# A change to a kernel

A Trainium2 kernel in raw Bass. Each change is traced through the code before it is run; then its result is given, and at the end why.

## The inputs

From the reference program:

~~~python
D_MODEL = 1024
BATCH = 1
SEQ = 512
DEPTH = 1
PLE_DIM = 256
D_MIX = D_MODEL
CONV_WIDTH = D_MIX // 2
CONV_HEADS = 8
POOL_WIDTH = D_MIX - CONV_WIDTH
POOL_WINDOWS = (2, 4, 8, 16)
POOL_GROUP = POOL_WIDTH // len(POOL_WINDOWS)
IN_PROJ_WIDTH = 3 * CONV_WIDTH + POOL_WIDTH
CONV_K = 3
PEER_HEADS = 8
PEER_QDIM = 256
PEER_HALF = PEER_QDIM // 2
N_KEYS = 128
N_EXPERTS = N_KEYS * N_KEYS
PEER_TOPK = 16
TOKEN_BLOCK = 128
EPS = 1e-6
DEPTH_2 = 2
CTX_LEN = 256
GRID_W = 64
N_MIXERS = 3
ROPE_BASE = 10000.0
BLOCK = 128
A_HEADS = 16
A_KV_HEADS = 4
A_GROUP = A_HEADS // A_KV_HEADS
A_HEAD_DIM = D_MODEL // A_HEADS
A_WIDTH = A_HEADS * A_HEAD_DIM
A_KV_WIDTH = A_KV_HEADS * A_HEAD_DIM
A_IN = 2 * A_WIDTH + 2 * A_KV_WIDTH
WINDOW = 128
B_HEADS = 16
B_NOPE = 64
B_ROPE = 32
B_V = 64
B_Q_LORA = D_MODEL // 2
B_KV_LORA = D_MODEL // 4
B_WIDTH = B_HEADS * B_V
B_IN = B_Q_LORA + B_KV_LORA + B_ROPE + B_WIDTH
C_INNER = 2 * D_MODEL
C_HEAD_DIM = 64
C_HEADS = C_INNER // C_HEAD_DIM
def setup_inputs(seed=0):
    out = dict(first_inputs(seed))
    for name, value in second_inputs(seed + 1).items():
        if name != "x":
            out[name + "_2"] = value
    return out
def setup_inputs(seed=0):
    import zlib
    import numpy as np
    out = dict(_drawn_inputs(seed))
    spreads = {}
    factors = {'g_ple': 7.696,
     'ctx_2': 3.675,
     'ada_b_2': 7.697,
     'norm_g_2': 8.0,
     'a_sink_2': 8.0,
     'b_q_norm_2': 8.0,
     'b_w_uq_2': 3.58,
     'b_kv_norm_2': 8.0}
    for name, (base, spread) in spreads.items():
        noise = np.random.default_rng([zlib.crc32(name.encode()), seed]).standard_normal(out[name].shape)
        drawn = base * np.exp(spread * noise) if base else spread * noise
        out[name] = __import__('jax').numpy.asarray(drawn.astype(out[name].dtype))
    for name, factor in factors.items():
        out[name] = (out[name] * factor).astype(out[name].dtype)
    return out
~~~

## The kernel

This version passes the check below. Parts that the changes do not touch are left out, as marked.

~~~python
import math
from collections import Counter
import numpy as np
import concourse.bass as bass
from concourse import mybir
from concourse.alu_op_type import AluOpType as ALU
F32 = mybir.dt.float32
F32R = mybir.dt.float32r
U32 = mybir.dt.uint32
AF = mybir.ActivationFunctionType
AX = mybir.AxisListType
P = 128
T = 512
NT = T // P
C = 256
TC = T + C
D = 1024
KC = D // P
EPS = 1e-6
# ... lines 20 to 39 left out
A_SCALE = 64 ** -0.5
B_SCALE = 96 ** -0.5
WINDOW = 128
MASKED = -1e30
SBUF_AT = 16512
UNITS = dict(w_in=16, w_o=8, w_q=16, up=KEYS, down=KEYS, ple=8, a_k=2, a_v=2, a_gate=8, a_q=8, a_out=8,
             b_kv=2, b_kr=1, b_q=4, b_gate=8, b_out=8)
VECTORS = dict(g_mix=8, g_ffn=8, g_ple=8, g_final=8, conv_w=12, pool_scale=4,
               ada_b=48, norm_g=16, final_g=8, sink=16, q_norm=4, kv_norm=2)
CONSTANTS = dict(ident=P, rot_a=P, rot_b=P, iota=P, mask=3 * P, cos_a=T, sin_a=T, cos_b=T, sin_b=T)
def columns(parts):
    at, out = 0, {}
    for name, n in parts.items():
        out[name] = (at, n)
        at += n
    return out, at
VEC, N_VEC = columns(VECTORS)
CON, N_CON = columns(CONSTANTS)
FIRST, N_UNITS = columns(UNITS)
def unit(name, n=0):
# ... lines 60 to 70 stand in the diff
SQUARES += [(name, c) for name in ("b_ctx", "b_x") for c in (6, 7)]
SQUARES += [("b_ckv_x", 0), ("b_ckv_x", 1), ("b_ckv_ctx", 0), ("b_ckv_ctx", 1)] + [("b_cq", c) for c in range(4)]
SQUARES += [("out", c) for c in range(KC)]
SQUARE_RING = 3
LAG = 3
class Signals:
    def __init__(self, nc, known):
        self.nc, self.known = nc, known
        self.sems, self.count, self.value = {}, Counter(), {}
    def sem(self, name):
        if name not in self.sems:
            self.sems[name] = self.nc.alloc_semaphore(name)
        return self.sems[name]
    def tick(self, name, key, by=1):
        assert (name, key) not in self.value, (name, key)
        self.count[name] += by
        self.value[name, key] = self.count[name]
        return self.sem(name), by
    def at(self, name, key):
        value = self.known[name, key] if self.known else 1
        return self.sem(name), value
def write(nc, d, known):
    s = Signals(nc, known)
    tick, at = s.tick, s.at
    nc.alloc_sbuf_tensor("fence", [P, 92 * T], F32)
# ... lines 96 to 111 left out
    xh, xl = rounded("x_high", 48, KC, T), rounded("x_low", 56, KC, T)
    c_both = rounded("ctx_both", 24, KC, 2 * C)
    ch, cl = c_both[:, :, 0:C], c_both[:, :, C:2 * C]
# ... lines 115 to 122 left out
    rstd = nc.alloc_sbuf_tensor("rstd", [P, T], F32)
# ... lines 124 to 128 left out
    bank = [psum[:, b * T:(b + 1) * T] for b in range(8)]
    def V(name, col=0):
        first = VEC[name][0] + col
        return vec[:, first:first + 1]
# ... lines 133 to 139 left out
    mix = area(24, KC, T)
# ... lines 141 to 175 left out
    sig = [area(46, T), area(47, T)]
    ctx, hc = area(32, KC, C), area(36, KC, C)
# ... lines 178 to 191 left out
    SINK = T + C
# ... lines 193 to 209 left out
    sums = {name: gathered_2 if name in ("final", "b_ctx") else gathered for name in GATHERED}
    inverse = {name: rstd_2 if name in ("a_ctx", "final", "b_ctx", "b_ckv_ctx") else rstd for name in NORMS}
    def square(name, c):
        return squares[SQUARES.index((name, c)) % SQUARE_RING][:, 0:NORMS[name][1]]
    def square_read(name, c):
        if name in GATHERED and c < KC - 1:
            return "gathered", (name, max(c, 1))
        return "norm_sum", (name, c)
    norm_src = {"mix": h, "ffn": h, "ple": h, "final": h, "a_x": h, "b_x": h, "out": h, "a_ctx": ctx, "b_ctx": ctx,
                "b_cq": cq, "b_ckv_x": ckv[:, :, 0:T], "b_ckv_ctx": ckv[:, :, T:TC]}
    norm_dst = norm_src | {"mix": xn, "ffn": xn, "ple": xn, "out": xn, "a_ctx": hc, "b_ctx": hc}
    def normed_at(name, c):
        return xn_a[:, c % 4, :] if name in ("a_x", "b_x") else norm_dst[name][:, c, :]
    def gain_of(name, c):
        of = {"mix": "g_mix", "ffn": "g_ffn", "ple": "g_ple", "final": "g_final", "out": "final_g", "b_cq": "q_norm",
              "b_ckv_x": "kv_norm", "b_ckv_ctx": "kv_norm"}
        if name in of:
            return V(of[name], c)
        if name == "a_x":
# ... lines 229 to 231 left out
    def shift_of(name, c):
        if name in ("mix", "ffn", "ple"):
# ... lines 234 to 236 left out
    def norm_parts(name):
        return (ch, cl) if name.endswith("ctx") else (xh, xl)
# ... lines 239 to 255 left out
        ADA_AT.setdefault(unit(name, n), []).append(len([j for js in ADA_AT.values() for j in js]))
# ... lines 257 to 296 left out
    def tensor(PE):
        PE.wait_ge(*at("filled", "eps"))
        def norm_sums(name):
            chunks, width, b = NORMS[name]
            for c in range(chunks):
                PE.wait_ge(*at("squared", (name, c)))
                PE.matmul(bank[b][:, 0:width], ones[:, :], square(name, c), start=c == 0,
                          stop=c == chunks - 1).then_inc(*tick("norm_sum", (name, c)))
        def gathered_sums(name):
            chunks, width, b = NORMS[name]
            PE.wait_ge(*at("gathered", (name, chunks - 2)))
            PE.matmul(bank[b][:, 0:width], ones[:, :], sums[name][:, 0:width], start=True, stop=False)
            PE.wait_ge(*at("squared", (name, chunks - 1)))
            PE.matmul(bank[b][:, 0:width], ones[:, :], square(name, chunks - 1), start=False, stop=True).then_inc(
                *tick("norm_sum", (name, chunks - 1)))
        def chunk(u, b, k, parts, start, stop):
            w = u % 2
            if parts is not None:
                PE.wait_ge(*at("low", (parts, k)))
            PE.matmul(bank[b], wh[w][:, k, :], xh[:, k, :], start=start, stop=False)
            PE.matmul(bank[b], wh[w][:, k, :], xl[:, k, :], start=False, stop=False)
            last = PE.matmul(bank[b], wl[w][:, k, :], xh[:, k, :], start=False, stop=stop)
            if stop:
                last.then_inc(*tick("unit", u))
        def on_x_pair(u, banks, parts):
            PE.wait_ge(*at("weights", u))
            for i in range(KC + LAG):
                if i < KC:
                    chunk(u, banks[0], i, parts, i == 0, i == KC - 1)
                if i == LAG:
                    PE.wait_ge(*at("weights", u + 1))
                if i >= LAG:
                    chunk(u + 1, banks[1], i - LAG, None, i == LAG, i == KC - 1 + LAG)
        def dense(u, b, rh, rl, n, m, parts, ks, done, order=range(KC)):
            out, w = bank[b][0:m, 0:n], u % 2
            for k in order[:ks]:
                if parts is not None:
                    PE.wait_ge(*at("low", (parts, k)))
# ... lines 335 to 338 left out
        def on_rest(u, b):
            PE.wait_ge(*low_done(u))
            for k in range(KC):
                PE.matmul(bank[b][:, 0:N], wh[u % 2][:, k, :], xh[:, k, PICKED:T], start=k == 0, stop=False)
                PE.matmul(bank[b][:, 0:N], wh[u % 2][:, k, :], xl[:, k, PICKED:T], start=False, stop=False)
                last = PE.matmul(bank[b][:, 0:N], wl[u % 2][:, k, :], xh[:, k, PICKED:T], start=False, stop=k == KC - 1)
            last.then_inc(*tick("unit", u))
        def on_x(u, b, m=P, parts=None, order=range(KC)):
            PE.wait_ge(*low_done(u))
            dense(u, b, xh, xl, T, m, parts, KC, ("unit", u), order)
        def on_context(u, b, m=P, parts=None):
            w = u % 2
            PE.wait_ge(*at("weights", u))
            for k in range(KC):
                if parts is not None:
                    PE.wait_ge(*at("low", (parts, k)))
                if k:
                    PE.matmul(bank[b][0:m, 0:C], wl[w][:, k, 0:m], ch[:, k, :], start=False, stop=False)
                last = PE.matmul(bank[b][0:m, :], wh[w][:, k, 0:m], c_both[:, k, :], start=k == 0, stop=k == KC - 1)
                if k == 0:
                    PE.matmul(bank[b][0:m, 0:C], wl[w][:, k, 0:m], ch[:, k, :], start=False, stop=False)
            last.then_inc(*tick("unit_ctx", u))
        def on_both(u, b, bc, m=P, parts=(None, None)):
            on_context(u, bc, m, parts[1])
            dense(u, b, xh, xl, T, m, parts[0], KC, ("unit", u))
        norm_sums("mix")
        for n in range(16):
            if n == 0:
                on_x_pair(unit("w_in"), (0, 1), "mix")
# ... lines 368 to 385 left out
        gathered_sums("ffn")
        PE.wait_ge(*at("mixed_in", 5))
        on_x_pair(unit("w_q"), (0, 1), "ffn")
# ... lines 389 to 401 left out
        def up_unit(i):
            if i >= 4:
                PE.wait_ge(*at("gelued", i - 4))
            elif i == 0:
                PE.wait_ge(*at("rooted", "ffn"))
# ... lines 407 to 452 left out
            PE.wait_ge(*at("weights", u))
            PE.wait_ge(*at("hidden_low", e))
            for n in range(KC):
                if e == 0 and n < 4:
                    PE.wait_ge(*at("staged", QUADS - 4 + n))
                elif e == 0:
                    PE.wait_ge(*at("gelued", KEYS - 8 + n))
                out = bank[n][:, PICKED:T]
                PE.matmul(out, wh[w][:, n, :], hh[:, r, :], start=e == 0, stop=False)
                PE.matmul(out, wh[w][:, n, :], hl[:, r, :], start=False, stop=False)
                last = PE.matmul(out, wl[w][:, n, :], hh[:, r, :], start=False, stop=e == KEYS - 1)
                if n == KC - 1:
                    last.then_inc(*tick("unit", u))
                if e == KEYS - 1:
                    if n == 0:
                        PE.wait_ge(*at("row_used", len(ROWS) - 1))
                    PE.matmul(bank[n][:, 0:PICKED], row_acc[:, n * P:(n + 1) * P], K("ident"), start=True,
                              stop=True).then_inc(*tick("summed_down", n))
        def embed(n):
# ... lines 472 to 486 stand in the diff
            if n >= 4:
                PE.wait_ge(*at("ple_gated", n - 4))
                embed(n)
        def rope(key, dst, b, rows, rot):
            PE.matmul(bank[b][0:rows, 0:T], rot, dst[0:rows, 0:T], start=True, stop=True).then_inc(
                *tick("rotated", key))
        on_context(unit("a_k"), 0, parts="a_ctx")
        (_, _, b), (_, _, bf) = NORMS["a_x"], NORMS["final"]
        PE.wait_ge(*at("gathered", ("a_x", KC - 2)))
        PE.matmul(bank[b], ones[:, :], sums["a_x"], start=True, stop=False)
        PE.wait_ge(*at("gathered", ("final", KC - 2)))
        PE.matmul(bank[b], ones[:, :], sums["final"], start=False, stop=False)
        PE.matmul(bank[bf], ones[:, :], sums["final"], start=True, stop=False)
        PE.wait_ge(*at("squared", ("a_x", KC - 1)))
        PE.matmul(bank[b], ones[:, :], square("a_x", KC - 1), start=False, stop=False)
        PE.wait_ge(*at("squared", ("final", KC - 1)))
        PE.matmul(bank[b], ones[:, :], square("final", KC - 1), start=False, stop=True).then_inc(
            *tick("norm_sum", ("a_x", KC - 1)))
        PE.matmul(bank[bf], ones[:, :], square("final", KC - 1), start=False, stop=True).then_inc(
            *tick("norm_sum", ("final", KC - 1)))
        PE.wait_ge(*at("ple_gated", 4))
        on_context(unit("a_k", 1), 4)
        PE.wait_ge(*at("sigmoid", 7))
        PE.wait_ge(*at("ple_gated", 7))
        on_x_pair(unit("a_k"), (1, 5), "a_x")
# ... lines 512 to 514 left out
        dense(unit("a_v", 0), 2, xh, xl, T, P, None, KC, ("unit", unit("a_v", 0)))
        PE.wait_ge(*at("rooted", "final"))
# ... lines 517 to 521 left out
        dense(unit("a_v", 1), 0, xh, xl, T, P, None, KC, ("unit", unit("a_v", 1)))
# ... lines 523 to 607 left out
        def a_weigh(i, piece):
# ... lines 609 to 615 left out
            for half in range(2):
# ... lines 617 to 619 left out
                if piece < 2 or piece >= 6:
# ... lines 621 to 624 left out
                    else:
                        last = PE.matmul(bank[6][rows, 0:C], v, far[:, j, T:TC], start=j == 0, stop=j == 1)
# ... lines 627 to 658 left out
        for k in range(KC):
            if k == KC // 2:
                gathered_sums("b_ctx")
# ... lines 662 to 664 left out
        on_context(unit("b_kv"), 1, parts="b_ctx")
        gathered_sums("b_x")
# ... lines 667 to 669 left out
        on_x_pair(unit("b_kv"), (0, 4), "b_x")
        on_both(unit("b_kr"), 2, 3)
        for n in range(4):
# ... lines 673 to 675 left out
            if n == 0:
# ... lines 677 to 679 left out
                norm_sums("b_ckv_x")
            elif n == 1:
                PE.wait_ge(*at("kr_ctx", 1))
                norm_sums("b_ckv_ctx")
        for n in range(KC):
# ... lines 685 to 691 left out
            if n == 0:
                norm_sums("b_cq")
# ... lines 694 to 705 left out
        def project(pair, step):
# ... lines 707 to 718 left out
            elif step == 1:
                PE.wait_ge(*at("k_head", (pair, 0)))
                for k in range(2):
                    last = PE.matmul(bank[7][:, 0:C], wk_v[w][:, k, :], ckv[:, k, T:TC], start=k == 0, stop=k == 1)
# ... lines 723 to 785 left out
        gathered_sums("out")
    def scalar(ACT):
        ACT.wait_ge(*at("filled", "eps"))
        def high_weights(u):
            if u >= N_UNITS:
                return
            ACT.wait_ge(*at(f"slot{u % RING}_loaded", u))
            if u >= 2:
                ACT.wait_ge(*at("unit", u - 2))
            ACT.activation(wh[u % 2], slots[u % RING], AF.Copy).then_inc(*tick("weights_high", u))
        def square_chunk(name, c):
# ... lines 797 to 799 left out
            scale = {"a_x": V("g_final", c), "final": EPS ** 0.5}.get(name, 1.0)
            ACT.activation(square(name, c), norm_src[name][:, c, :], AF.Square, scale=scale).then_inc(
                *tick("squared", (name, c)))
        def root(name):
            chunks, width, b = NORMS[name]
            ACT.wait_ge(*at("norm_sum", (name, chunks - 1)))
            bias = eps[:, 1:2] if name == "a_x" else eps[:, 0:1]
            scale = 1.0 / (EPS * chunks * P) if name == "final" else 1.0 / (chunks * P)
            ACT.activation(inverse[name][:, 0:width], bank[b][:, 0:width], AF.Sqrt, bias=bias, scale=scale).then_inc(
                *tick("rooted", name))
        def highs(name):
            for c in range(NORMS[name][0]):
                high = norm_parts(name)[0][:, c, :]
                ACT.wait_ge(*at("normed", (name, c)))
                if shift_of(name, c) is None:
                    ACT.activation(high, normed_at(name, c), AF.Copy).then_inc(*tick("high", (name, c)))
                else:
                    ACT.activation(high, normed_at(name, c), AF.Identity, bias=shift_of(name, c)).then_inc(
                        *tick("high", (name, c)))
        def load_root_table():
            ACT.activation(small[:, 0, 0:1], eps[:, 0:1], AF.Sqrt)
        def high_part(name, k, src, high):
            ACT.activation(high, src, AF.Copy).then_inc(*tick("high", (name, k)))
        load_root_table()
        for c in range(KC):
            ACT.wait_ge(*at(f"x{c // 2}_loaded", 0))
            square_chunk("mix", c)
        high_weights(unit("w_in"))
        high_weights(unit("w_in", 1))
        ACT.wait_ge(*at("vec_loaded", 0))
        root("mix")
        highs("mix")
        for n in range(16):
            u = unit("w_in", n)
            if n:
                high_weights(u + 1)
# ... lines 836 to 838 left out
            if n % 2 == 0 and n < 12:
                ACT.wait_ge(*at("unit", u))
                ACT.activation(up[:, n, PAD:PAD + T] if n < 4 else z[:, (n - 4) // 2, :], bank[n % 4], AF.Copy).then_inc(
                    *tick(*taken(n)))
            if n % 2 == 0 and 6 <= n <= 12:
                c = (n - 6) // 2
                ACT.wait_ge(*at("z", c))
                ACT.activation(mix[:, c, :], z[:, c, :], AF.Copy, scale=V("conv_w", 4 + c)).then_inc(*tick("conv0", c))
        for g in range(4):
            ACT.wait_ge(*at("pool_sum", g))
            ACT.activation(mix[:, 4 + g, :], bank[4 + g], AF.Copy, scale=V("pool_scale", g)).then_inc(
                *tick("pool_scaled", 3 - g))
        ACT.wait_ge(*at("unit", unit("w_in", 15)))
        for c in MIX_ORDER:
            ACT.wait_ge(*(at("convolved", c) if c < 4 else at("pool_scaled", 7 - c)))
            high_part("mixer", c, mix[:, c, :], xh[:, c, :])
        load_root_table()
        for n in range(8):
            high_weights(unit("w_o", n) + 1)
            if n:
                ACT.wait_ge(*at("mixed_in", n - 1))
                square_chunk("ffn", n - 1)
        ACT.wait_ge(*at("con_loaded", 0))
        ACT.wait_ge(*at("mixed_in", 7))
        square_chunk("ffn", 7)
        high_weights(unit("w_q", 1))
        root("ffn")
        highs("ffn")
        for n in range(16):
            u = unit("w_q", n)
            if n:
                high_weights(u + 1)
            if n % 2 == 0:
                ACT.wait_ge(*at("unit", u))
                ACT.activation(q[:, n, :], bank[n % 4], AF.Copy).then_inc(*tick("q_a", n))
        def one_hots(i):
# ... lines 875 to 878 left out
            for j in range(QUAD):
                t = PICKED + i * QUAD + j
                last = ACT.activation(hot1[:, b * QUAD + j, :], iota, AF.Square, bias=entry[1][:, t:t + 1], scale=-1.0)
            last.then_inc(*tick("distance", i))
            ACT.wait_ge(*at("distance", i))
            ACT.activation(group, group, AF.Relu, bias=ones[:, 0:1], scale=-1.0).then_inc(*tick("hot1_odd", i))
        def up_unit(i):
            u = unit("up", i)
            high_weights(u + 1)
# ... lines 888 to 898 left out
        for half in range(2):
            ACT.wait_ge(*at("x_turned", half))
            ACT.activation(x_rows[0:PICKED, half * T:(half + 1) * T], bank[6 + half][0:PICKED, :], AF.Copy).then_inc(
# ... lines 902 to 917 left out
        def stage_gates(i):
# ... lines 919 to 922 left out
            ACT.activation(stage[half % 2][:, :, where * QUAD:(where + 1) * QUAD],
                           bank[i % 4].rearrange("p (j k) -> p k j", j=QUAD), AF.Copy).then_inc(*tick("staged", i))
# ... lines 925 to 932 left out
        for a in range(3):
            ACT.wait_ge(*at("turned", a))
            ACT.activation(entry[a][:, PICKED:T], bank[a][:, PICKED:T], AF.Copy).then_inc(*tick("entered", a))
# ... lines 936 to 939 left out
                stage_gates(i)
            gelu_rows(("up", n))
            if n in (KEYS - UNDER_ROUTER - 5, KEYS - UNDER_ROUTER - 3):
                for part in (0, 1):
                    ACT.wait_ge(*at(f"g_out{part}", STAGES - 2 + part))
                load_gates((n + UNDER_ROUTER + 5 - KEYS) // 2)
        def hidden_high(e):
            if e >= DOWN_RING:
                ACT.wait_ge(*at("unit", unit("down", e - DOWN_RING)))
            ACT.wait_ge(*at("weighted", e))
            ACT.activation(hh[:, e % DOWN_RING, :], hidden[:, e % HID_RING, :], AF.Copy).then_inc(
                *tick("hidden_high", e))
        hidden_high(0)
        for e in range(KEYS):
            high_weights(unit("down", e) + 1)
            if e + 1 < KEYS:
                hidden_high(e + 1)
            if e % BLOCK == 0 and 0 < e < KEYS - BLOCK:
                load_gates(e // BLOCK + 1)
# ... lines 959 to 970 stand in the diff
            square_chunk("final", c)
        for n in range(KC):
# ... lines 973 to 982 stand in the diff
                    square_chunk("a_ctx", c)
            elif n == 2:
                root("a_ctx")
                square_final(0)
                square_final(1)
            elif n == 3:
                highs("a_ctx")
            if n >= 3:
                square_final(n - 1)
        load_root_table()
        square_final(7)
        high_weights(unit("a_k", 1))
        root("a_x")
        root("final")
        highs("a_x")
        for p in range(2):
            u = unit("a_k", p)
            if p:
                high_weights(u + 1)
            ACT.wait_ge(*at("unit", u))
            ACT.activation(kt[:, p, 0:T], bank[(1, 5)[p]], AF.Copy).then_inc(*tick("kt", p))
        for p in range(2):
            u = unit("a_v", p)
            high_weights(u + 1)
            ACT.wait_ge(*at("unit", u))
            ACT.activation(v_rows[p][:, 0:T], bank[(2, 0)[p]], AF.Copy).then_inc(*tick("v_rows", p))
        def v_evict(p):
            ACT.wait_ge(*at("v_turned", p))
            ACT.activation(vt[:, :, p * P:(p + 1) * P], PT[:, 0:TC].rearrange("p (t v) -> p t v", v=P), AF.Copy).then_inc(
# ... lines 1012 to 1017 left out
        for n in range(KC):
            u = unit("a_gate", n)
            high_weights(u + 1)
# ... lines 1021 to 1026 left out
        for i in range(8):
            u = unit("a_q", i)
            high_weights(u + 1)
# ... lines 1030 to 1032 left out
            ACT.activation(qr[i][:, 0:T], bank[2 * (i % 4)], AF.Copy, scale=A_SCALE).then_inc(*tick("qr", i))
        ACT.activation(mask_r[:, 3 * P:4 * P], K("ident"), AF.Copy)
        ACT.activation(mask_r[:, 0:3 * P], K("mask"), AF.Copy).then_inc(*tick("mask_r", 0))
# ... lines 1036 to 1044 left out
        def a_turn(j):
# ... lines 1046 to 1053 left out
            if near:
                first = tiles[0] * 2 * P + (t + 1) * P
                where = local[:, first:first + near * 2 * P].rearrange("p (n c) -> p n c", c=2 * P)[:, :, 0:P]
                ACT.activation(where, pt[:, 0:near * P].rearrange("p (n c) -> p n c", c=P), AF.Copy)
            there = far[:, :, t * P:(t + 1) * P]
            if near < 3:
                last = ACT.activation(there, pt[:, near * P:(near + 2) * P].rearrange("p (n c) -> p n c", c=P), AF.Copy)
            else:
                ACT.activation(there[:, 0, :], pt[:, 3 * P:4 * P], AF.Copy)
                last = ACT.activation(there[:, 1, :], bank[7][:, half * P:(half + 1) * P], AF.Copy)
# ... lines 1064 to 1075 left out
        for k in range(KC):
            high_part("a_go_x", k, a_go[:, k, 0:T], xh[:, k, :])
        load_root_table()
        for n in range(6):
            high_weights(unit("a_out", n) + 1)
            if n:
                ACT.wait_ge(*at("a_out", n - 1))
                square_chunk("b_ctx", n - 1)
                square_chunk("b_x", n - 1)
        high_weights(unit("a_out", 7))
        ACT.wait_ge(*at("a_out", 5))
        square_chunk("b_ctx", 5)
        square_chunk("b_x", 5)
        for c in (6, 7):
            ACT.wait_ge(*at("a_ctx_out", c))
            square_chunk("b_ctx", c)
        root("b_ctx")
        highs("b_ctx")
        ACT.wait_ge(*at("a_out", 6))
        square_chunk("b_x", 6)
        high_weights(unit("b_kv"))
        ACT.wait_ge(*at("a_out", 7))
        square_chunk("b_x", 7)
        high_weights(unit("b_kv", 1))
        root("b_x")
        highs("b_x")
        for n in range(2):
            u = unit("b_kv", n)
            if n:
                high_weights(u + 1)
            ACT.wait_ge(*at("unit", u))
            ACT.activation(ckv[:, n, 0:T], bank[(0, 4)[n]], AF.Copy).then_inc(*tick("ckv", n))
        u = unit("b_kr")
        high_weights(u + 1)
# ... lines 1110 to 1113 left out
        for i in range(2):
            ACT.activation(kh[0][:, i, 0:T], bank[2], AF.Copy).then_inc(*tick("kr_x", i))
        for n in range(4):
            u = unit("b_q", n)
            high_weights(u + 1)
            ACT.wait_ge(*at("unit", u))
            ACT.activation(cq[:, n, :], bank[B_BANKS[n]], AF.Copy).then_inc(*tick("cq", n))
# ... lines 1121 to 1128 left out
        for n in range(KC):
            u = unit("b_gate", n)
            if n < KC - 1:
                high_weights(u + 1)
# ... lines 1133 to 1143 left out
        for n in range(2 * (TC // P)):
            t, half = divmod(n, 2)
            ACT.wait_ge(*at("v_up", n))
            ACT.activation(vp[:, t, half * T:(half + 1) * T], bank[B_BANKS[n % 8]], AF.Copy).then_inc(*tick("vp", n))
        def project(pair, step):
            k, q = kh[pair % 2], qh[pair % 2]
            if step < 2:
                cols, n = (slice(0, T), T) if step == 0 else (slice(T, TC), C)
# ... lines 1152 to 1154 left out
                ACT.activation(k[0:64, 0, cols], bank[7][0:64, 0:n], AF.Copy)
                ACT.activation(k[64:P, 1, cols], bank[7][64:P, 0:n], AF.Copy).then_inc(*tick("k_head", (pair, step)))
            else:
                i = step - 2
                ACT.wait_ge(*at("q_up", (pair, i)))
                ACT.activation(q[plain_rows[i], i, :], bank[7][plain_rows[i], :], AF.Copy,
                               scale=B_SCALE).then_inc(*tick("qh", (pair, i)))
        def b_exponents(j):
            exponents("b", j, b_prob, 0, TC, j - PROBS)
        def b_turn(j):
# ... lines 1165 to 1168 left out
            ACT.activation(b_probt[t // 2][half][:, :, t % 2 * P:(t % 2 + 1) * P],
                           PT[:, 0:TC].rearrange("p (n c) -> p n c", c=P), AF.Copy).then_inc(*tick("prob_t", ("b", j)))
# ... lines 1171 to 1181 left out
        high_weights(unit("b_out"))
        ACT.wait_ge(*at("b_gated", 7))
        for k in range(KC):
            high_part("b_go", k, b_go[:, k, :], xh[:, k, :])
        load_root_table()
        for n in range(KC):
            high_weights(unit("b_out", n) + 1)
# ... lines 1189 to 1194 left out
    def vector(DVE):
        DVE.wait_ge(*at("vec_loaded", 0))
        def low_weights(u):
            if u >= N_UNITS:
                return
            DVE.wait_ge(*at("weights_high", u))
            DVE.tensor_tensor(wl[u % 2], slots[u % RING], wh[u % 2].bitcast(F32), ALU.subtract).then_inc(
                *tick("weights", u))
        def invert(name):
            one = inverse[name][:, 0:NORMS[name][1]]
            DVE.wait_ge(*at("rooted", name))
            DVE.reciprocal(one, one).then_inc(*tick("rstd", name))
            DVE.wait_ge(*at("rstd", name))
        def normalise_chunk(name, c):
            DVE.scalar_tensor_tensor(normed_at(name, c), norm_src[name][:, c, :], gain_of(name, c),
                                     inverse[name][:, 0:NORMS[name][1]], ALU.mult, ALU.mult).then_inc(
                                         *tick("normed", (name, c)))
        def norm(name):
            def low_part(c):
                high, low = (x[:, c, :] for x in norm_parts(name))
                shift = shift_of(name, c)
                DVE.wait_ge(*at("high", (name, c)))
                DVE.scalar_tensor_tensor(low, normed_at(name, c), 0.0 if shift is None else shift, high.bitcast(F32),
                                         ALU.add, ALU.subtract).then_inc(*tick("low", (name, c)))
            invert(name)
            chunks = NORMS[name][0]
            for c in range(chunks):
                normalise_chunk(name, c)
                if name in SPLIT_NORMS and c:
                    low_part(c - 1)
            if name in SPLIT_NORMS:
                low_part(chunks - 1)
        def low_part(name, k, src, high, low):
            DVE.wait_ge(*at("high", (name, k)))
            DVE.tensor_tensor(low, src, high.bitcast(F32), ALU.subtract).then_inc(*tick("low", (name, k)))
# ... lines 1230 to 1232 left out
        def modulate(u):
            for j in ADA_AT[u]:
                DVE.wait_ge(*at(f"ada{j % ADA_RING}_in", j))
                for i in range(2):
                    if j and i == 0:
                        DVE.wait_ge(*at("ada_used", (j - 1, 0)))
                    DVE.scalar_tensor_tensor(ada_w[j % ADA_RING] if i else spent, ada_w[j % ADA_RING], 1.0,
                                             cond[:, i, :], ALU.mult, ALU.mult,
                                             accum_out=ada_v[:, 2 * j + i:2 * j + i + 1]).then_inc(
                                                 *tick("ada_used", (j, i)))
        low_weights(unit("w_in"))
        low_weights(unit("w_in", 1))
        norm("mix")
        DVE.wait_ge(*at("cond", 0))
        for n in range(16):
            u = unit("w_in", n)
            if n:
                low_weights(u + 1)
# ... lines 1251 to 1254 left out
            elif n % 2 and n < 12:
# ... lines 1256 to 1258 left out
                DVE.tensor_tensor(z[:, c, :], bank[n % 4], z[:, c, :], ALU.mult).then_inc(*tick(*taken(n)))
            elif n >= 8 and n % 2 == 0:
                c = (n - 8) // 2
                y = mix[:, c, :]
                DVE.wait_ge(*at("conv0", c))
                step(("conv1", c), DVE.scalar_tensor_tensor(y[:, 1:T], z[:, c, 0:T - 1], V("conv_w", c), y[:, 1:T],
                                                            ALU.mult, ALU.add))
                DVE.scalar_tensor_tensor(y[:, 0:T - 1], z[:, c, 1:T], V("conv_w", 8 + c), y[:, 0:T - 1],
                                         ALU.mult, ALU.add).then_inc(*tick("conv2", c))
            if n >= 12:
# ... lines 1269 to 1271 left out
                DVE.tensor_tensor(mix[:, c, :], bank[n % 4], mix[:, c, :], ALU.mult).then_inc(*tick(*taken(n)))
        for c in MIX_ORDER:
            if c >= 4:
                DVE.wait_ge(*at("pool_scaled", 7 - c))
            low_part("mixer", c, mix[:, c, :], xh[:, c, :], xl[:, c, :])
        for n in range(8):
            u = unit("w_o", n)
            low_weights(u + 1)
# ... lines 1280 to 1284 left out
        low_weights(unit("w_q", 1))
        norm("ffn")
        for n in range(16):
            u = unit("w_q", n)
            if n:
                low_weights(u + 1)
# ... lines 1291 to 1294 left out
        def finish_gates(job):
# ... lines 1296 to 1300 left out
            DVE.tensor_tensor(gate[:, t, cols].rearrange("p (n k) -> p n k", k=TOPK), e,
                              tot.rearrange("p (t o) -> p t o", o=1).to_broadcast([P, NT, TOPK]), ALU.mult).then_inc(
                                  *tick("gated", job))
            DVE.wait_ge(*at("gated", job))
        def route(job):
# ... lines 1306 to 1355 left out
            DVE.tensor_tensor(ex[job % 2], top, top[:, :, 0:1].to_broadcast([P, NT, TOPK]), ALU.subtract).then_inc(
# ... lines 1357 to 1362 left out
            for i in range(2):
                place = abf[:, i, :, :].rearrange("p t (k o) -> p (t k) o", o=1).to_broadcast([P, NT * TOPK, TOPK])
                step(("eq", job, i), DVE.tensor_tensor(eq, iota16, place, ALU.is_equal))
                for t in range(NT):
                    e = eq[:, t * TOPK:(t + 1) * TOPK, :]
                    last = DVE.tensor_tensor(
                        e, e, indf[:, i, t, :].rearrange("p (o a) -> p o a", o=1).to_broadcast([P, TOPK, TOPK]), ALU.mult)
# ... lines 1370 to 1373 left out
        def use_row(j):
# ... lines 1375 to 1377 left out
            if table == "u":
                if entry == 0:
                    DVE.wait_ge(*at("x_rows", 1))
                DVE.scalar_tensor_tensor(one, one, 1.0, x_rows, ALU.mult, ALU.mult,
# ... lines 1382 to 1384 left out
            if entry % GROUP == 0:
# ... lines 1386 to 1388 left out
                DVE.tensor_tensor(row_w[:, group], row_act[:, group], gate[:, 0, group], ALU.mult).then_inc(
# ... lines 1390 to 1392 left out
            if entry == 0:
                DVE.tensor_scalar(row_acc, one, weight_of, None, ALU.mult).then_inc(*tick("row_used", j))
            else:
                DVE.wait_ge(*at("row_used", ROWS.index(("v", entry - 1))))
                DVE.scalar_tensor_tensor(row_acc, one, weight_of, row_acc, ALU.mult, ALU.add).then_inc(
                    *tick("row_used", j))
        for job in range(JOBS):
            route(job)
            if job == 1:
                step("choice", DVE.scalar_tensor_tensor(choice_f, idx[0][:, 0, :], float(KEYS), idx[1][:, 0, :],
                                                        ALU.mult, ALU.add))
# ... lines 1404 to 1406 left out
        def one_hots(i):
# ... lines 1408 to 1415 left out
            for j in range(QUAD):
                t = first + j
                last = DVE.tensor_scalar(hot0[:, b * QUAD + j, :], iota, entry[0][:, t:t + 1], entry[2][:, t:t + 1],
                                         ALU.is_equal, ALU.mult)
            last.then_inc(*tick("hot0", i))
        DVE.wait_ge(*at("entered", 2))
        for n in range(1, KEYS - UNDER_ROUTER):
            for i in range(quads_before(n - 1), quads_before(n)):
                one_hots(i)
            low_weights(unit("up", UNDER_ROUTER + n) + 1)
            for j in ROWS_AT["up", n]:
                use_row(j)
        def weigh_hidden(e):
            one = hidden[:, e % HID_RING, :].rearrange("p (s t) -> p s t", t=STAGE)
            block = weight[:, e // BLOCK % 2 * STAGES:(e // BLOCK % 2 + 1) * STAGES, :]
            gates = block.rearrange("p s (e t) -> p s e t", t=STAGE)[:, :, e % BLOCK, :]
            DVE.wait_ge(*at(f"hidden{e % HID_RING}_in", e))
            DVE.wait_ge(*at(f"g{e // BLOCK % 2}_in", e // BLOCK))
            DVE.tensor_tensor(one, one, gates, ALU.mult).then_inc(*tick("weighted", e))
        def hidden_low(e):
            DVE.wait_ge(*at("weighted", e))
            DVE.wait_ge(*at("hidden_high", e))
            DVE.tensor_tensor(hl[:, e % DOWN_RING, :], hidden[:, e % HID_RING, :],
                              hh[:, e % DOWN_RING, :].bitcast(F32), ALU.subtract).then_inc(*tick("hidden_low", e))
        weigh_hidden(0)
        hidden_low(0)
        for e in range(KEYS):
            if e + 1 < KEYS:
                weigh_hidden(e + 1)
            low_weights(unit("down", e) + 1)
            if e + 1 < KEYS:
# ... lines 1447 to 1455 stand in the diff
                                         ALU.add))
        ng = vec[:, VEC["norm_g"][0]:VEC["norm_g"][0] + 16].rearrange("p (l c) -> p l c", c=KC)
        for j in range(2):
            for layer in range(2):
                gain = ada[:, layer, 1, :, j]
                DVE.scalar_tensor_tensor(gain, gain, 1.0, ng[:, layer, :], ALU.add, ALU.mult).then_inc(
                    *tick("gains", (j, layer)))
        DVE.wait_ge(*at("gains", (0, 0)))
# ... lines 1464 to 1473 stand in the diff
            DVE.wait_ge(*at("embedded", n))
            DVE.tensor_tensor(sig[n % 2], sig[n % 2], bank[4 + n % 4], ALU.mult).then_inc(*tick("ple_gated", n))
            DVE.wait_ge(*at("ple_gated", n))
            DVE.tensor_tensor(h[:, n, :], h[:, n, :], sig[n % 2], ALU.add).then_inc(*tick("ple_added", n))
            if n == 2:
                norm("a_ctx")
        DVE.wait_ge(*at("ple_added", 7))
        low_weights(unit("a_k", 1))
        norm("a_x")
        def rope(key, dst, b, rows, cos, sin, rotated=None):
            DVE.wait_ge(*at("rotated", rotated or key))
            DVE.tensor_tensor(tmp[rows, 0:T], bank[b][rows, 0:T], sin, ALU.mult).then_inc(*tick("rope_sin", key))
            step(("rope_cos", key), DVE.tensor_tensor(dst[rows, 0:T], dst[rows, 0:T], cos, ALU.mult))
            DVE.tensor_tensor(dst[rows, 0:T], dst[rows, 0:T], tmp[rows, 0:T], ALU.add).then_inc(*tick("roped", key))
            DVE.wait_ge(*at("roped", key))
        def context_sum(u, b, dst, rows=slice(0, P)):
            DVE.wait_ge(*at("unit_ctx", u))
            return DVE.tensor_reduce(dst, bank[b][rows, :].rearrange("p (a c) -> p c a", a=2), AX.X, ALU.add)
        def a_rope(key, dst, b):
            rope(key, dst, b, slice(0, P), K("cos_a"), K("sin_a"))
        for p in range(2):
            context_sum(unit("a_k", p), (0, 4)[p], kt[:, p, T:TC]).then_inc(*tick("kt_ctx", p))
        low_weights(unit("a_v", 0))
        a_rope(("k", 0), kt[:, 0, :], 6)
        low_weights(unit("a_v", 1))
        context_sum(unit("a_v", 0), 7, v_rows[0][:, T:TC]).then_inc(*tick("v_rows_ctx", 0))
        a_rope(("k", 1), kt[:, 1, :], 6)
        low_weights(unit("a_gate"))
        context_sum(unit("a_v", 1), 3, v_rows[1][:, T:TC]).then_inc(*tick("v_rows_ctx", 1))
        invert("final")
        for n in range(KC):
            u = unit("a_gate", n)
            low_weights(u + 1)
            normalise_chunk("final", n)
            context_sum(u, 2 * (n % 4) + 1, a_go[:, n, T:TC]).then_inc(*tick("a_gate_ctx", n))
        for i in range(8):
            u = unit("a_q", i)
            low_weights(u + 1)
# ... lines 1512 to 1515 left out
            DVE.tensor_scalar(qr[i][:, T:TC], qr[i][:, T:TC], A_SCALE, None, ALU.mult).then_inc(*tick("qr_ctx", i))
# ... lines 1517 to 1524 left out
        def normalise(key, j, probs, n):
# ... lines 1526 to 1528 left out
            DVE.tensor_scalar(pr[:, 0:n], pr[:, 0:n], sm[:, 3:4], None, ALU.mult).then_inc(*tick("normed", (key, j)))
# ... lines 1530 to 1535 left out
        def a_gates(i, part):
            chunk = (i % 2) * 4 + i // 2
            where, n = (slice(0, T), T) if part == 0 else (slice(T, TC), C)
            go = a_go[:, chunk, where]
            DVE.wait_ge(*at("weighed", ("a", i, part)))
            DVE.tensor_tensor(go, bank[6][:, 0:n], go, ALU.mult).then_inc(*tick("a_gated", (i, part)))
# ... lines 1542 to 1560 left out
        for k in range(KC):
            low_part("a_go_x", k, a_go[:, k, 0:T], xh[:, k, :], xl[:, k, :])
        def context_out(n, b):
            gain = ada[:, 0, 2, n, 1:2]
            DVE.wait_ge(*at("unit_ctx", unit("a_out", n)))
            step(("a_ctx_out", n), DVE.scalar_tensor_tensor(ctx[:, n, :], bank[b][:, 0:C], gain, ctx[:, n, :],
                                                            ALU.mult, ALU.add))
            DVE.scalar_tensor_tensor(ctx[:, n, :], bank[b][:, C:2 * C], gain, ctx[:, n, :],
                                     ALU.mult, ALU.add).then_inc(*tick("a_ctx_out", n))
        def x_out(n, b):
            DVE.wait_ge(*at("unit", unit("a_out", n)))
            DVE.scalar_tensor_tensor(h[:, n, :], bank[b], ada[:, 0, 2, n, 0:1], h[:, n, :], ALU.mult, ALU.add).then_inc(
                *tick("a_out", n))
        for n in range(6):
            low_weights(unit("a_out", n) + 1)
            context_out(n, 2 * (n % 3) + 1)
            x_out(n, 2 * (n % 3))
        low_weights(unit("a_out", 7))
# ... lines 1579 to 1581 left out
        norm("b_ctx")
        x_out(6, 0)
        low_weights(unit("b_kv"))
        x_out(7, 2)
        low_weights(unit("b_kv", 1))
        DVE.wait_ge(*at("a_out", 7))
        norm("b_x")
        for n in range(2):
            context_sum(unit("b_kv", n), (1, 5)[n], ckv[:, n, T:TC]).then_inc(*tick("ckv_ctx", n))
        low_weights(unit("b_kr"))
        u = unit("b_kr")
        low_weights(u + 1)
        for i in range(2):
            context_sum(u, 3, kh[0][:, i, T:TC]).then_inc(*tick("kr_ctx", i))
        low_weights(unit("b_q", 1))
# ... lines 1597 to 1602 left out
        low_weights(unit("b_q", 2))
        norm("b_ckv_x")
        low_weights(unit("b_q", 3))
        norm("b_ckv_ctx")
        low_weights(unit("b_gate"))
        for n in range(KC - 1):
            low_weights(unit("b_gate", n) + 1)
            if n == 1:
                norm("b_cq")
# ... lines 1612 to 1615 left out
        def b_rope(pair, i):
            DVE.wait_ge(*at("q_up", (pair, i)))
            DVE.scalar_tensor_tensor(qh[pair % 2][rope_rows[i], i, :], bank[7][rope_rows[i], :], B_SCALE,
                                     both_b[rope_rows[i], :], ALU.mult, ALU.mult).then_inc(
                                         *tick("roped", ("qh", pair, i)))
        def b_gates(pair):
            gx = b_go[:, pair, 0:T]
            DVE.wait_ge(*at("weighed", ("b", pair, 1)))
            DVE.tensor_tensor(gx, bank[6], gx, ALU.mult).then_inc(*tick("b_gated", pair))
# ... lines 1625 to 1641 left out
        low_weights(unit("b_out"))
        DVE.wait_ge(*at("b_gated", 7))
        for k in range(KC):
            low_part("b_go", k, b_go[:, k, :], xh[:, k, :], xl[:, k, :])
        for n in range(KC):
            b, u = 2 * (n % 4), unit("b_out", n)
            low_weights(u + 1)
            DVE.wait_ge(*at("unit", u))
            DVE.scalar_tensor_tensor(h[:, n, :], bank[b], ada[:, 1, 2, n, 0:1], h[:, n, :], ALU.mult, ALU.add).then_inc(
                *tick("b_out", n))
        DVE.wait_ge(*at("b_out", 7))
        norm("out")
    def gpsimd(POOL):
# ... lines 1655 to 1657 left out
        def gather(name, c):
            total = sums[name][:, 0:NORMS[name][1]]
            if c == 0:
                return
            if c == 1:
                POOL.wait_ge(*at("squared", (name, 0)))
            else:
                POOL.wait_ge(*at("gathered", (name, c - 1)))
            POOL.wait_ge(*at("squared", (name, c)))
            POOL.tensor_tensor(total, square(name, 0) if c == 1 else total, square(name, c), ALU.add).then_inc(
                *tick("gathered", (name, c)))
# ... lines 1669 to 1672 left out
        for g, w in enumerate(POOL_WINDOWS):
# ... lines 1674 to 1683 left out
            POOL.tensor_tensor(pooled[:, g, :], src[:, lo:lo + T], inv_count[:, g, :], ALU.mult).then_inc(
                *tick("window", (g, "mean")))
            POOL.wait_ge(*at("window", (g, "mean")))
            POOL.tensor_tensor(pooled[:, g, :], pooled[:, g, :], up[:, g, PAD:PAD + T], ALU.subtract).then_inc(
                *tick("pooled", g))
        for c in range(KC - 1):
            gather("ffn", c)
        def fetch_row(j):
            if j >= len(ROWS):
                return
            if j >= ROW_RING:
                POOL.wait_ge(*at("row_used", j - ROW_RING))
            table, entry = ROWS[j]
            POOL.indirect_dma_start(rows[j % ROW_RING], None, d[f"{table}_rows"], bass.IndirectOffsetOnAxis(
                ap=chosen[:, entry:entry + 1].bitcast(U32), axis=0)).then_inc(*tick(f"row{j % ROW_RING}_in", j, 16))
        for i in range(UNDER_ROUTER + 1):
            u = unit("up", i) + 1
            POOL.wait_ge(*at("weights_high", u))
            POOL.tensor_tensor(wl[u % 2], slots[u % RING], wh[u % 2].bitcast(F32), ALU.subtract).then_inc(
                *tick("weights_pool", u))
            if i == JOB_UNIT[2] + 1:
                POOL.wait_ge(*at("chosen", 0))
            if JOB_UNIT[2] + 1 <= i < JOB_UNIT[2] + 1 + ROW_RING:
                fetch_row(i - JOB_UNIT[2] - 1)
            for row in FETCH_AT.get(i, []):
                fetch_row(row + ROW_RING)
        for kind, n in ROW_STEPS[JOBS:]:
# ... lines 1711 to 1716 stand in the diff
            gather("b_ctx", c)
            gather("b_x", c)
        gather("b_ctx", 6)
        gather("b_x", 6)
        for c in range(KC - 1):
            gather("out", c)
    def sync(SP):
        def load_unit(u):
            if RING <= u < N_UNITS:
                SP.wait_ge(*low_done(u - RING))
            if unit("down") <= u < unit("ple"):
                e = u - unit("down")
                SP.dma_start(slots[u % RING].rearrange("p k n -> p (k n)"), d["v_rows"][e * P:(e + 1) * P, :]).then_inc(
                    *tick(f"slot{u % RING}_loaded", u, 16))
            elif u < N_UNITS:
                at_u = u if u < unit("down") else u - KEYS
                SP.dma_start(slots[u % RING], d["stream"][at_u, :, :, :]).then_inc(
                    *tick(f"slot{u % RING}_loaded", u, 16))
        def load(name, key, dst, src):
# ... lines 1736 to 1791 left out
        for u in range(unit("ple") + RING + 1, unit("a_k") + RING + 1):
# ... lines 1793 to 1838 left out
        at = CON[name][0]
# ... lines 1840 to 1857 left out
def kernel(**inputs):
# ... lines 1859 to 1890 left out
    vectors = dict(
        g_mix=column(a["g_mix"]), g_ffn=column(a["g_ffn"]), g_ple=column(a["g_ple"]),
# ... lines 1893 to 1921 left out
~~~

## The check

Each version is built for the chip and then run in the instruction-level simulator with its race detector on. The run must end, and the outputs must be finite and agree with the reference within bounds. A version can fail by a data race, a semaphore race, a deadlock, NaN or inf, wrong values, a read of memory that it has not written, or a refusal by the build. The simulator fills memory that was never written with NaN and refuses most reads of bytes that still belong to an earlier tile.

## Change 1, to the kernel above

~~~diff
--- before.py
+++ after.py
@@ -60,11 +60,11 @@
     return FIRST[name][0] + n
 W_IN = [12, 13, 14, 15, 4, 8, 5, 9, 6, 10, 7, 11, 0, 1, 2, 3]
 MIX_ORDER = [4, 5, 6, 7, 0, 1, 2, 3]
-NORMS = {"mix": (KC, T, 0), "ffn": (KC, T, 4), "ple": (KC, T, 0), "a_ctx": (KC, C, 3), "a_x": (KC, T, 2),
+NORMS = {"mix": (KC, T, 0), "ffn": (KC, T, 4), "ple": (KC, T, 2), "a_ctx": (KC, C, 3), "a_x": (KC, T, 2),
          "final": (KC, T, 3), "b_ctx": (KC, C, 7), "b_x": (KC, T, 6), "b_ckv_x": (2, T, 4), "b_ckv_ctx": (2, C, 3),
          "b_cq": (4, T, 2), "out": (KC, T, 1)}
-SPLIT_NORMS = ("mix", "ffn", "ple", "a_x", "a_ctx", "b_x", "b_ctx")
-GATHERED = ("ffn", "a_x", "final", "b_x", "b_ctx", "out")
+SPLIT_NORMS = ("mix", "ffn", "a_x", "a_ctx", "b_x", "b_ctx")
+GATHERED = ("ffn", "ple", "a_x", "final", "b_x", "b_ctx", "out")
 SQUARES = [(name, c) for name in ("mix", "ffn", "ple", "a_ctx") for c in range(KC)]
 SQUARES += [(name, c) for c in range(KC) for name in ("a_x", "final")]
 SQUARES += [(name, c) for c in range(6) for name in ("b_ctx", "b_x")]
@@ -472,15 +472,14 @@
             for k in range(2):
                 last = PE.matmul(bank[4 + n % 4], ple_w[:, k, n, :], emb[:, k, :], start=k == 0, stop=k == 1)
             last.then_inc(*tick("embedded", n))
-        norm_sums("ple")
+        on_x_pair(unit("ple"), (0, 1), "ple")
+        gathered_sums("ple")
         PE.wait_ge(*at("ple_loaded", 0))
         PE.wait_ge(*at("emb_loaded", 0))
-        PE.wait_ge(*at("peer_added", 7))
         for n in range(4):
             embed(n)
-        on_x_pair(unit("ple"), (0, 1), "ple")
         for n in range(2, KC):
-            PE.wait_ge(*at("sigmoid", n - 2))
+            PE.wait_ge(*at("ple_scaled", n - 2))
             on_x(unit("ple", n), n % 2)
             if n == 2:
                 norm_sums("a_ctx")
@@ -959,12 +958,12 @@
             gelu_rows(("down", e))
             if e == LAST_ROWS:
                 load_root_table()
+        high_weights(unit("ple", 1))
         for c in range(KC):
             ACT.wait_ge(*at("peer_added", c))
+            ACT.activation(xh[:, c, :], h[:, c, :], AF.Copy, scale=V("g_ple", c)).then_inc(*tick("high", ("ple", c)))
             square_chunk("ple", c)
-        high_weights(unit("ple", 1))
         root("ple")
-        highs("ple")
         def square_final(c):
             ACT.wait_ge(*at("ple_added", c))
             square_chunk("a_x", c)
@@ -973,10 +972,8 @@
             u = unit("ple", n)
             if n:
                 high_weights(u + 1)
-            if n >= 2:
-                ACT.wait_ge(*at("ple_added", n - 2))
-            ACT.wait_ge(*at("unit", u))
-            ACT.activation(sig[n % 2], bank[n % 2], AF.Sigmoid).then_inc(*tick("sigmoid", n))
+            ACT.wait_ge(*at("ple_scaled", n))
+            ACT.activation(sig[n % 2], sig[n % 2], AF.Sigmoid).then_inc(*tick("sigmoid", n))
             if n == 1:
                 ACT.wait_ge(*at("ctx_loaded", 0))
                 for c in range(KC):
@@ -1447,9 +1444,18 @@
                 hidden_low(e + 1)
             for j in ROWS_AT["down", e]:
                 use_row(j)
+        def ple_low(c):
+            DVE.wait_ge(*at("high", ("ple", c)))
+            DVE.scalar_tensor_tensor(xl[:, c, :], h[:, c, :], V("g_ple", c), xh[:, c, :].bitcast(F32), ALU.mult,
+                                     ALU.subtract).then_inc(*tick("low", ("ple", c)))
         for n in range(KC):
             DVE.wait_ge(*at("summed_down", n))
             DVE.tensor_tensor(h[:, n, :], bank[n], h[:, n, :], ALU.add).then_inc(*tick("peer_added", n))
+            if n:
+                ple_low(n - 1)
+            if n == 1:
+                low_weights(unit("ple", 1))
+        ple_low(KC - 1)
         DVE.wait_ge(*at("ada_used", (47, 1)))
         biased = ada_v.rearrange("p (a j) -> p a j", j=2)
         step("biased", DVE.tensor_tensor(biased, biased, ada_b.rearrange("p (a o) -> p a o", o=1).to_broadcast([P, 48, 2]),
@@ -1464,10 +1470,12 @@
         first = VEC["g_final"][0]
         step("fin_gain", DVE.tensor_tensor(fin_gain[:, :], ada[:, 0, 1, :, 0], vec[:, first:first + KC], ALU.mult))
         sinks = vec[:, VEC["sink"][0]:VEC["sink"][0] + 16]
-        DVE.wait_ge(*at("peer_added", 7))
-        low_weights(unit("ple", 1))
-        norm("ple")
+        invert("ple")
         for n in range(KC):
+            DVE.wait_ge(*at("unit", unit("ple", n)))
+            if n >= 2:
+                DVE.wait_ge(*at("ple_added", n - 2))
+            DVE.tensor_tensor(sig[n % 2], bank[n % 2], rstd[:, :], ALU.mult).then_inc(*tick("ple_scaled", n))
             if n:
                 low_weights(unit("ple", n) + 1)
             DVE.wait_ge(*at("sigmoid", n))
@@ -1711,6 +1719,8 @@
             for j in ROWS_AT[kind, n]:
                 fetch_row(j + ROW_RING)
         for c in range(KC - 1):
+            gather("ple", c)
+        for c in range(KC - 1):
             gather("a_x", c)
             gather("final", c)
         for c in range(6):
~~~

### Trace

1. Hunks in order.
- `NORMS["ple"]` moves its sum from bank 0 to bank 2. `SPLIT_NORMS` loses "ple" and `GATHERED` gains it, so `sums["ple"]` is `gathered` and `square_read` changes for it.
- PE: `on_x_pair(unit("ple"), (0, 1), "ple")` now comes first, then `gathered_sums("ple")`, then the embeds. The `peer_added 7` wait goes, and `sigmoid n-2` becomes `ple_scaled n-2`.
- ACT before the loop: `high_weights(unit("ple", 1))` moves up, `xh[:, c, :]` is written from `h` scaled by g_ple, and `highs("ple")` goes.
- ACT in the loop: waits `ple_scaled n` in place of `ple_added n-2` and `unit`; the sigmoid runs in place on `sig`.
- DVE after down: `ple_low` writes `xl`, interleaved with `peer_added`; `low_weights(unit("ple", 1))` moves to n == 1.
- DVE before the loop: `invert("ple")` replaces `norm("ple")`; in the loop, a product bank[n % 2] * rstd goes to `sig[n % 2]`, ticking `ple_scaled`.
- POOL: `gather("ple", c)` before a_x and final.

2. Mathematics. The old input was h * g * rstd, where rstd depends on the token, which is the free dimension. It factors out of the matmul, so (W(h*g)) * rstd is the same quantity. The sum through the ones matrix puts the same value on every partition, so `rstd[:, :]` fits the bank's 512 columns. Values hold up.

3. Are the banks free when reused? Bank 0: chunk 0 waits `low ("ple", 0)`, which follows `high 0`, which follows `peer_added 0`, the read of bank 0. Bank 1 starts at i = 3, after low 0 to 3, so `peer_added 1` is done. By i = 7 PE has waited for `low ("ple", 7)`, hence `peer_added 7`. `gathered_sums` on bank 2 and the embeds on banks 4 to 7 come later in that queue. The dropped `peer_added 7` wait is covered by `low ("ple", 7)`.

4. Does the start of the phase make progress? ACT's `high_weights(unit("ple", 1))` needs the unit u-2, the last down unit, which PE ticks without waiting for this phase. DVE n = 0 does `peer_added 0`. At n = 1 it does `peer_added 1`, then `ple_low(0)`, which waits `high 0`; ACT needs only `peer_added 0` and the weights. Then `low_weights(unit("ple", 1))` waits weights that ACT issued before its loop. A middle trip, n = 4, waits `high 3`, which needs `peer_added 3`; the square of chunk 2 in front of it needs no more than earlier ring reads. Last, `ple_low(7)` waits `high 7`. This section runs through.

5. Gather chain. `gather("ple", 0)` returns; c = 1 waits squared 0 and 1; c = 6 ticks `gathered ("ple", 6)`, the key `chunks - 2` that PE waits for. Chunk 7 is added by PE, and `norm_sum ("ple", 7)` is ticked for `root`. The next writer of `gathered` is a_x, whose squares need `ple_added`, which lies behind `rooted "ple"`, so PE's read has finished. The wait lines inside `square_chunk` are left out.

6. `xh` and `xl` are now written while the last `summed_down` matmul may still run. Whether areas 48 to 63 hold anything else then is in left-out lines. Not settled, and not used in the verdict.

7. The `sig` slots. `ple_scaled n` waits `ple_added n-2`, the last reader of that slot; sigmoid n waits `ple_scaled n`; the gating product waits `sigmoid n`. PE overwrites bank n % 2 only after `ple_scaled n-2`, its sole reader. That data flow is ordered.

8. Now the loop's queues, since ACT depends on DVE for every sigmoid. Trip 0: DVE waits `unit 0`, ticks `ple_scaled 0`, waits `sigmoid 0`; ACT answers. Then `embedded 0`, `ple_gated 0`, `ple_added 0`. Trip 1: DVE ticks `ple_scaled 1`, then `low_weights` of unit 2, whose high part ACT issued at the top of its trip 1. ACT does sigmoid 1, then the a_ctx squares. Squares from chunk 3 on need ring reads by PE's `norm_sums("a_ctx")`. PE reaches that after `on_x` of unit 2, which needs `ple_scaled 0` and the weights of unit 2, both present. Trip 1 completes.

9. Trip 2: DVE waits `unit 2` and `ple_added 0`, ticks `ple_scaled 2`, does the weights of unit 3, waits `sigmoid 2`. ACT does sigmoid 2, then `root("a_ctx")` and `square_final(0)`, `square_final(1)`. DVE ends trip 2 with `if n == 2: norm("a_ctx")`.

10. What does `norm("a_ctx")` need? "a_ctx" is still in `SPLIT_NORMS`. `invert` waits `rooted "a_ctx"`, which is available. It then issues `normalise_chunk` 0 and 1 and calls `low_part(0)`, which has `DVE.wait_ge(*at("high", (name, c)))`, that is `high ("a_ctx", 0)`.

11. Who ticks `high ("a_ctx", 0)`? Only `highs("a_ctx")` on ACT, under `elif n == 3`. In trip 3 the lines before it are `high_weights(u + 1)`, then the new `ACT.wait_ge(*at("ple_scaled", n))` with n = 3, then the sigmoid. So ACT cannot reach `highs("a_ctx")` before `ple_scaled 3`.

12. Who ticks `ple_scaled 3`? DVE, at the head of its trip 3, after all of `norm("a_ctx")` in trip 2. DVE is stopped at `high ("a_ctx", 0)`. The Trainium skill gives ScalarE and VectorE strict FIFO queues, so neither engine can pass its wait. ACT waits for `ple_scaled 3`, DVE waits for `high ("a_ctx", 0)`: a cycle.

13. Could a semaphore count satisfy either wait early? The values come from `known`, one per key in counting order. Earlier `high` ticks stop at `("ple", 7)`, below the a_ctx key; `ple_scaled` stops at trip 2's tick. Before the change ACT's trip 3 waited `ple_added 1` and `unit 3`, neither behind `norm("a_ctx")`, so the cycle is new.

14. Remaining places: the in-place sigmoid on an SBUF tile and DVE's one PSUM input with one SBUF input are legal operands. POOL's added gathers touch only SBUF.

15. Weighing: the ACT–DVE cycle in trip 3 arises on every schedule. The possible overlap of `xh` with down-phase buffers cannot be judged from the printed lines. The forecast is a deadlock, with ACT held at `ple_scaled 3` and DVE at `high ("a_ctx", 0)`.

Verdict before the run: it deadlocks (chance of passing: 3 in 100).

### Result

The version deadlocked.

~~~text
DeadlockException: Deadlock detected!
simulate(): machine quiescent with 62 timeline(s) still parked — deadlock:
  core 0 I-10236: parked on SemWait { wait: SyncWait { sync_type: semaphore, id: 116, ant_name: Some("weights"), wait_mode: sem_ge_imm, wait_value: Some(212), wait_reg: None }, receive_overhead_ns: 29 }
  core 0 I-1025
~~~

## Trying a fix

Steps 10 to 12 found it: ACT parks at `ple_scaled` 3 and DVE at `high ("a_ctx", 0)`. The printed wait, `weights` at 212, is likely PE in `on_x(unit("ple", 4))`; the message is cut after it. ACT must run `highs("a_ctx")` in trip 2.

~~~diff
--- before.py
+++ after.py
@@ -983,5 +983,4 @@
                 square_final(0)
                 square_final(1)
-            elif n == 3:
                 highs("a_ctx")
             if n >= 3:
~~~

`highs("a_ctx")` now needs only `normed` ticks from DVE's trip 2, whose `sigmoid` 2 and `rooted` ACT has already given, so both engines reach trip 3. `square_final(0)` and `square_final(1)` wait for nothing behind `norm("a_ctx")`. Tick order within each semaphore stays. The main risk is what the deadlock may have hidden: step 6's early writes of `xh` and `xl`, whose areas may still hold down-phase data in left-out lines. Chance of passing: 69 in 100.

The patched version passed the check.

The run confirms that calling `highs("a_ctx")` in ACT's trip 2 cures the deadlock, and that the early writes of `xh` and `xl` raise no error in the simulator; the patched version was not run on a chip. ACT now waits in trip 2 for the a_ctx chunks that DVE normalises before it takes up trip 3. Trip 2 is not the only place that would serve, as the try's "must" suggests: what breaks the cycle is that `highs("a_ctx")` stands ahead of ACT's wait for `ple_scaled` 3. Placing the parked `weights` wait in `on_x(unit("ple", 4))` leaned on left-out counts and stays likely.

## Why change 1 failed

The rule is in the code: each engine's waits stand in its program order. The Trainium skill adds that ScalarE and VectorE queues are strict FIFO. Before the change, ACT's trip 3 waited for `ple_added 1` and `unit 3`, both available without `norm("a_ctx")`, and that kept the late `highs("a_ctx")` safe. A chip would hang too (not run).

The trace in hindsight. Steps 10 to 12 decided it, and step 13 rightly shows the cycle is new. Step 6, on whether areas 48 to 63 are in use elsewhere, rested on left-out lines. The patched version keeps those `xh` and `xl` writes, so the simulator found no race there in that version. Step 5 left the wait lines in `square_chunk` open; the same pass covers them, in the simulator only. The trace did not follow PE to the parked "weights" wait that the message prints.

To carry over. When an engine gains a wait on another engine's tick, check all that the other engine must get through before that tick, in the same trip or an earlier one: none of it may wait, directly or through a third engine, on something that the first engine issues only after its new wait.
